# A change to a kernel

A Trainium2 kernel in raw Bass. Each change is traced through the code before it is run; then its result is given, and at the end why.

## The inputs

From the reference program:

~~~python
D_MODEL = 1024
BATCH = 1
SEQ = 512
DEPTH = 2
DEC_BATCH = 8
DEC_SEQ = 16
PAST_LEN = 1024
CHUNK = 64
N_MIXERS = 2
N_ATTN = (DEPTH + 1) // 2
N_GMLP = DEPTH // 2
N_HEADS = 8
HEAD_DIM = D_MODEL // N_HEADS
N_KV_HEADS = 2
ROPE_FRAC_DIV = 4
ROPE_THETA = 500000.0
N_IDX_HEADS = 8
IDX_DIM = 64
TOPK_MAX = 256
Q_BLOCK = 128
O_Q = N_HEADS * HEAD_DIM
O_K = O_Q + N_KV_HEADS * HEAD_DIM
O_V = O_K + N_KV_HEADS * HEAD_DIM
O_QI = O_V + N_IDX_HEADS * IDX_DIM
O_KI = O_QI + IDX_DIM
ATTN_PROJ = O_KI + N_IDX_HEADS
D_GM = D_MODEL
GM_GROUPS = 8
GM_CHUNK = 128
D_FF = 2816
CONV_W = 3
PLE_DIM = 256
EPS = 1e-6
NEG_INF = -1e30
kernel_name = 'hybrid_dsa_gmlp_streaming_step'
_drawn_inputs = setup_inputs
def setup_inputs(seed: int = 0) -> dict:
    key = jax.random.key(seed)
    ks = jax.random.split(key, 32)
    f32 = jnp.float32
    def nrm(k, shape, scale):
        return jax.random.normal(k, shape, f32) * scale
    def gain(k, shape):
        return 1.0 + 0.05 * jax.random.normal(k, shape, f32)
    return {
        'x_prompt': nrm(ks[0], (BATCH, SEQ, D_MODEL), 1.0),
        'x_sample': nrm(ks[1], (DEC_BATCH, DEC_SEQ, D_MODEL), 1.0),
        'cache_k': nrm(ks[2], (N_ATTN, DEC_BATCH, PAST_LEN, N_KV_HEADS, HEAD_DIM), 1.0),
        'cache_v': nrm(ks[3], (N_ATTN, DEC_BATCH, PAST_LEN, N_KV_HEADS, HEAD_DIM), 1.0),
        'cache_kidx': nrm(ks[4], (N_ATTN, DEC_BATCH, PAST_LEN, IDX_DIM), 1.0),
        'state_ffn_conv': nrm(ks[5], (DEPTH, DEC_BATCH, CONV_W - 1, 2 * D_FF), 1.0),
        'p_prompt': nrm(ks[6], (DEPTH, BATCH, SEQ, PLE_DIM), 1.0),
        'p_sample': nrm(ks[7], (DEPTH, DEC_BATCH, DEC_SEQ, PLE_DIM), 1.0),
        'norm_mix': gain(ks[8], (DEPTH, D_MODEL)),
        'attn_w_in': nrm(ks[9], (N_ATTN, D_MODEL, ATTN_PROJ), D_MODEL ** -0.5),
        'attn_q_norm': gain(ks[10], (N_ATTN, HEAD_DIM)),
        'attn_k_norm': gain(ks[11], (N_ATTN, HEAD_DIM)),
        'attn_w_out': nrm(ks[12], (N_ATTN, N_HEADS * HEAD_DIM, D_MODEL), (N_HEADS * HEAD_DIM) ** -0.5),
        'gmlp_w_in': nrm(ks[13], (N_GMLP, D_MODEL, 2 * D_GM), D_MODEL ** -0.5),
        'gmlp_v_norm': gain(ks[14], (N_GMLP, D_GM)),
        'gmlp_w_spatial': nrm(ks[15], (N_GMLP, GM_GROUPS, GM_CHUNK, GM_CHUNK), GM_CHUNK ** -0.5),
        'gmlp_b_spatial': gain(ks[16], (N_GMLP, GM_GROUPS, GM_CHUNK)),
        'gmlp_w_out': nrm(ks[17], (N_GMLP, D_GM, D_MODEL), D_GM ** -0.5),
        'norm_ffn': gain(ks[18], (DEPTH, D_MODEL)),
        'ffn_w_up': nrm(ks[19], (DEPTH, D_MODEL, 2 * D_FF), D_MODEL ** -0.5),
        'ffn_conv_w': nrm(ks[20], (DEPTH, CONV_W, 2 * D_FF), CONV_W ** -0.5),
        'ffn_conv_b': nrm(ks[21], (DEPTH, 2 * D_FF), 0.01),
        'ffn_w_down': nrm(ks[22], (DEPTH, D_FF, D_MODEL), D_FF ** -0.5),
        'norm_ple': gain(ks[23], (DEPTH, D_MODEL)),
        'ple_w_gate': nrm(ks[24], (DEPTH, D_MODEL, D_MODEL), D_MODEL ** -0.5),
        'ple_w_proj': nrm(ks[25], (DEPTH, PLE_DIM, D_MODEL), PLE_DIM ** -0.5),
    }
def setup_inputs(seed=0):
    import zlib
    import numpy as np
    out = dict(_drawn_inputs(seed))
    spreads = {}
    factors = {'attn_q_norm': 6.177, 'ffn_conv_b': 6.374, 'norm_ple': 5.291, 'gmlp_b_spatial': 2.678}
    for name, (base, spread) in spreads.items():
        noise = np.random.default_rng([zlib.crc32(name.encode()), seed]).standard_normal(out[name].shape)
        drawn = base * np.exp(spread * noise) if base else spread * noise
        out[name] = __import__('jax').numpy.asarray(drawn.astype(out[name].dtype))
    for name, factor in factors.items():
        out[name] = (out[name] * factor).astype(out[name].dtype)
    return out
~~~

## The kernel

This version passes the check below. Parts that the changes do not touch are left out, as marked.

~~~python
from contextlib import ExitStack
import concourse.bass as bass
from concourse import mybir
F32, F32R, BF16 = mybir.dt.float32, mybir.dt.float32r, mybir.dt.bfloat16
ACT = mybir.ActivationFunctionType
ALU = mybir.AluOpType
AX = mybir.AxisListType.X
P = 128
D = 1024
KC = D // P
TP, NB, TQ = 512, 8, 16
TS = NB * TQ
T = TP + TS
# ... lines 14 to 41 left out
def counts(keys):
    return {k: n + 1 for n, k in enumerate(keys)}
def phases():
    out = [("qkv", [KC] * 9), ("attn_out", [KC] * 4)]
    for l in range(2):
        if l:
            out += [("gmlp_v", [KC] * 4), ("gmlp_u", [KC] * 4), ("gmlp_out", [KC] * 4)]
        for q, n in enumerate(PARTS):
            out += [(f"up{l}{q}", [KC] * n), (f"down{l}{q}", [n] * 4)]
        out.append((f"ple{l}", [PC] + [KC] * 4))
    return out
PH = phases()
UNITS = [(name, i, k) for name, ks in PH for i, k in enumerate(ks)]
BASE = {}
for _n, (_name, _i, _k) in enumerate(UNITS):
# ... lines 57 to 69 left out
OPERANDS = ["mix0", "attn", "ffn0", "ple0", "mix1", "gate", "ffn1", "ple1"]
NORMS = ["mix0", "ffn0", "ple0", "mix1", "ffn1", "ple1"]
def bass_hybrid_step(nc, weights, xT_in, pT_in, gains_in, qkgain_in, rope_in, ident_in, onehot_in, qeq_in,
                     keyT_in, val_in, kidxT_in, pastT_in, convw_in, vgain_in, spat_in, spat_s_in, sbias_in,
                     yT_out, k_out, v_out, ki_out, gv_out, conv_out):
    with ExitStack() as ctx:
        def sb(name, shape, dt=F32, stack=ctx):
            return stack.enter_context(nc.sbuf_tensor(name, shape, dt))
        def sem(name):
            return ctx.enter_context(nc.semaphore(name))
        with ExitStack() as oh:
            onehot = sb("onehot", [P, NB * P], BF16, oh)
        with ExitStack() as ix:
# ... lines 83 to 88 left out
            qeq = sb("qeq", [P, TQ], F32, ix)
            found = sb("found", [P, 8], F32, ix)
            guess = sb("guess", [P, 2], mybir.dt.int32, ix)
        xT = sb("xT", [P, KC, T])
        w_raw = [sb(f"w_raw{i}", [P, KC * WU]) for i in range(2)]
        with ExitStack() as ix:
            relu_all = [sb(f"relu_s{i}", [P, KEYS], F32, ix) for i in range(3)] + [relu_last]
            relu_s = [relu_all[0:2], relu_all[2:4]]
            found_eq, found_rank = relu_all[0:2]
        with ExitStack() as ix:
# ... lines 99 to 105 stand in the diff
        ident = sb("ident", [P, P])
        ident_b = sb("ident_b", [P, P], BF16)
        ones = sb("ones", [P, P])
        eps = sb("eps", [P, 1])
        gains = sb("gains", [P, 6, KC])
        convw = sb("convw", [P, 2, 2 * FC, 4])
        pastT = sb("pastT", [P, 2 * FC, 2 * NB])
        tails = sb("tails", [P, 2 * FC, 2 * (NB + 1)])
        rcol = sb("rcol", [P, 8, TT])
        warm = sb("warm", [P, 1])
        at = ExitStack()
        qT = sb("qT", [P, H, T], F32, at)
        kT = sb("kT", [P, G, T], F32, at)
        vtok = sb("vtok", [P, TT, G * P], F32, at)
        qiT = sb("qiT", [P, HI // 2, TP], F32, at)
        q_smp = sb("q_smp", [P, NB, H * TQ], F32, at)
# ... lines 122 to 124 left out
        pj = ExitStack()
# ... lines 126 to 143 left out
        ad = ExitStack()
# ... lines 145 to 152 left out
        with ExitStack() as over:
# ... lines 154 to 161 left out
        with ExitStack() as over:
# ... lines 163 to 168 left out
        with ExitStack() as ff:
# ... lines 170 to 173 left out
        with ExitStack() as pl:
# ... lines 175 to 178 left out
        with ExitStack() as gm:
# ... lines 180 to 183 left out
        with ExitStack() as top:
# ... lines 185 to 197 left out
        psum = ctx.enter_context(nc.psum_tensor("psum", [P, 8, 512], F32))
        flat = psum[:, :, :].rearrange("p b c -> p (b c)")
# ... lines 200 to 203 left out
        by_proj = [u for u, (name, _, k) in enumerate(UNITS) if k == PC]
        by_act = [u for u, (name, _, _) in enumerate(UNITS) if name == "qkv"]
        wide = [u for u, (name, _, _) in enumerate(UNITS) if name == "gmlp_v"]
# ... lines 207 to 210 left out
        up_unit = {(l, off_part[q] + i): FIRST[f"up{l}{q}"] + i
                   for l in range(2) for q, n in enumerate(PARTS) for i in range(n)}
# ... lines 213 to 225 left out
        x_ready, n_x_ready = sem("x_ready"), counts([(s, n) for s in ("mix1", "out") for n in range(KC)])
        squared, n_squared = sem("squared"), counts(norm_keys)
        summed, n_summed = sem("summed"), counts(norm_keys)
        X_LOADS = [(0, 1), (1, 2), (2, 3), (3, 4), (4, 6), (6, 8)]
        W0_PARTS = [(0, 2), (2, 4), (4, 8)]
        s_x = [sem(f"s_x{i}") for i in range(len(X_LOADS))]
        x_load = {n: s_x[i] for i, (n0, n1) in enumerate(X_LOADS) for n in range(n0, n1)}
        s_gain = sem("s_gain")
        s_const = sem("s_const")
        s_const_pool = sem("s_const_pool")
        col_sum, n_col_sum = sem("col_sum"), counts(["mix0", "mix1"])
        col_ms, n_col_ms = sem("col_ms"), counts(["mix0", "mix1"])
        col_rms, n_col_rms = sem("col_rms"), counts(["mix0", "mix1"])
# ... lines 239 to 244 stand in the diff
        head_rms, n_head_rms = sem("head_rms"), counts(range(Q, V))
        head_inv, n_head_inv = sem("head_inv"), counts(range(Q, V))
        head_normed, n_head_normed = sem("head_normed"), counts(range(Q, V))
        z_done, n_z_done = sem("z_done"), counts(range(V))
        turned, n_turned = sem("turned"), counts([(i, e) for i in range(V) for e in range(1 if i == KI else 2)])
        turned_out, n_turned_out = sem("turned_out"), counts(list(n_turned))
        s_kout = sem("s_kout")
        s_vout = sem("s_vout")
        s_kiout = sem("s_kiout")
        idx_s = [(m, c, r) for m in range(NB // 2) for c in range(3) for r in range(2)]
# ... lines 255 to 336 left out
        def f32(ap):
            return ap.bitcast(F32)
# ... lines 339 to 344 left out
        def score_bank(s):
            if s < S1:
                return psum[:, 2, P:2 * P]
            return psum[:, (s - S1) % 3, 0:P * (att[s][1] + 1)]
        def turned_bank(s):
            if s < S1:
                return psum[:, 5, P:2 * P]
            return psum[:, 3 + (s - S1) % 3, 0:P * (att[s][1] + 1)]
# ... lines 353 to 366 left out
        def _(sp):
# ... lines 368 to 386 left out
            for i, (k0, k1) in enumerate(W0_PARTS):
# ... lines 388 to 434 left out
            for l in range(2):
# ... lines 436 to 438 left out
                first_ple = FIRST[f"ple{l}"]
                for u in range(done, first_ple):
                    if u == FIRST["gmlp_v"] + 2:
                        sp.wait_ge(x_ready, n_x_ready["mix1", KC - 1])
# ... lines 443 to 467 left out
        def index_pe(pe, turn, part_q):
            pe.wait_ge(free_act, n_free_act[INDEX_AFTER, 1])
            pe.wait_ge(turned_out, n_turned_out[KI, 0])
            def samples(m, c, k0, w):
# ... lines 472 to 483 left out
                for r in range(2):
                    rows = slice(DI * r, DI * r + DI)
                    pe.matmul(psum[:, sample_bank(m, c, r), 0:w], qi_two[rows, m, :], kidx_b[m % 2][rows, k0:k0 + w],
                              start=True, stop=True).then_inc(idx_s_ready, 1)
            def sel(m, c, k0, w):
# ... lines 489 to 492 left out
                for r in range(2):
                    k = m // 2 + 2 * r
                    last = pe.matmul(psum[32 * k:32 * k + 32, 4 + c, 0:w], w_sel[:, k, m % 2, :],
# ... lines 496 to 498 left out
            def head_pair(n):
# ... lines 500 to 504 left out
                for half in range(2):
                    j, h = idx_p[2 * n + half]
                    rows, w = slice(DI * half, DI * half + DI), P * (j + 1)
                    pe.matmul(psum[:, pair_bank(n) + half, 0:w], qiT[rows, h // 2, P * j:P * j + P],
# ... lines 509 to 515 left out
            for m in range(NB // 2):
                for c, (k0, w) in enumerate(chunks(KEYS)):
# ... lines 518 to 520 left out
            for c, (k0, w) in enumerate(chunks(KEYS)):
# ... lines 522 to 528 left out
        def attention_pe(pe, open_output):
            pe.wait_ge(free_act, n_free_act[LAST["qkv"], 1])
            pe.wait_ge(turned_out, len(n_turned_out))
            def scores(s):
# ... lines 533 to 550 left out
                for c, (k0, w) in enumerate(chunks(PAST)):
                    pe.matmul(psum[:, c, 0:w], onehot[:, P * a:P * a + P], bias_s[:, k0:k0 + w],
                              start=True, stop=False, skip_group_check=True)
                for c, (k0, w) in enumerate(chunks(KEYS)):
                    if k0 == PAST:
                        pe.wait_ge(exp_done, n_exp_done[s - 1])
                        for g in range(G):
                            pe.matmul(psum[64 * g:64 * g + 64, c, 0:w], onehot[:, P * a + 64 * g:P * a + 64 * g + 64],
                                      bias_s[:, k0:k0 + w], start=True, stop=False, skip_group_check=True)
                    for g in range(G):
                        last = pe.matmul(psum[64 * g:64 * g + 64, c, 0:w],
# ... lines 562 to 579 left out
            def weigh(s):
# ... lines 581 to 584 left out
                o = psum[:, 6 + s % 2, :]
# ... lines 586 to 597 left out
            def turn_rows(s):
                pe.wait_ge(o_scaled, n_o_scaled[s])
                pe.transpose(psum[:, 6 + s % 2, P:2 * P], o_row[s % 2][:, :], ident[:, :]).then_inc(o_turned, 1)
# ... lines 601 to 615 left out
        def _(pe):
# ... lines 617 to 662 left out
            def product_a(u, hi, lo, ready=None):
# ... lines 664 to 668 left out
                for j, tiles in enumerate((range(4), (4,))):
# ... lines 670 to 674 left out
                    if ready and j == 0:
                        for k in range(KC):
# ... lines 677 to 681 left out
                            for t in tiles:
                                out = psum[:, t // 2, WU * (t % 2):WU * (t % 2) + w]
                                for n, (x, ww) in enumerate(((hi, wh), (hi, wl), (lo, wh))):
# ... lines 685 to 691 left out
                    for t in tiles:
                        out = psum[:, 2 * j + t % 4 // 2, WU * (t % 2):WU * (t % 2) + w]
                        for k in range(KC):
                            for n, (x, ww) in enumerate(((hi, wh), (hi, wl), (lo, wh))):
# ... lines 696 to 701 left out
            def product_v(u, ready):
# ... lines 703 to 705 left out
                if u == wide[1]:
                    for k in range(KC // 2, KC):
                        ready(k)
                    col_stats("mix1")
                    row_stats("mix1")
                def part(t, k):
                    for n, (x, ww) in enumerate(((a_hi, wh), (a_hi, wl), (a_lo, wh))):
                        last = pe.matmul(psum[:, V_BANK[t], :].rearrange("p (a c) -> p a c", a=2),
# ... lines 714 to 716 left out
                if u == wide[0]:
                    for k in range(KC // 2):
                        ready(k)
                        for t in range(TT):
                            if k == 0 and V_BANK[t] < 4:
                                free(u, V_BANK[t] // 2)
                            last = part(t, k)
                    last.then_inc(product, 1)
                    return
                for t in range(TT):
                    if u == wide[2]:
                        pe.wait_ge(free_act, n_free_act[wide_end[0], t])
                    for k in range(KC // 2):
                        last = part(t, k)
# ... lines 731 to 734 left out
            def part_q(n):
# ... lines 736 to 742 left out
                out = psum[:, t // 2, WU * (t % 2):WU * (t % 2) + WU]
                for k in ((0, 1, 2), (3, 4, 5), (6, 7))[third]:
                    for i, (x, ww) in enumerate(((a_hi_0, wh), (a_hi_0, wl), (a_lo_0, wh))):
# ... lines 746 to 749 left out
            def product_ki(u, hi, lo):
# ... lines 751 to 753 left out
                for k in range(KC):
                    if k == 3:
                        pe.wait_ge(s_const, 16 * 5)
                        pe.wait_ge(s_const_pool, 2)
                        pe.transpose(psum[:, 5, P:2 * P], qkgain[:, 0, :], ident[:, :])
                        col_stats("mix0")
                    for n, (w, x) in enumerate(((wh, hi), (wh, lo), (wl, hi))):
                        for i in range(2):
                            last = pe.matmul(psum[0:WKI, 6 + i, 0:T // 2], w[:, k, :], x[:, k, i * T // 2:(i + 1) * T // 2],
                                             start=(k == 0 and n == 0), stop=(k == KC - 1 and n == 2))
                last.then_inc(product, 1)
            def turn_ki():
                u = KI
                pe.wait_ge(free_act, n_free_act[u, 0])
                for t in range(TT):
                    last = pe.transpose(psum[:, 3, WKI * t:WKI * t + WKI], z_ki[0:WKI, P * t:P * t + P],
# ... lines 770 to 772 left out
            def product_proj(u, l):
                wh = w_hi(u)[:, 0:PC * D].rearrange("p (k c) -> p k c", k=PC)
                wl = w_lo(u)[:, 0:PC * D].rearrange("p (k c) -> p k c", k=PC)
                lower_part(pe, u)
                pe.wait_ge(p_lo_ready, n_p_lo_ready[l])
                for c in range(KC):
                    if c < 2:
                        free(u, c)
                    else:
                        pe.wait_ge(proj_ready, n_proj_ready[l, c - 2])
                    for k in range(PC):
                        for n, (w, x) in enumerate(((wh, p_hi), (wh, p_lo), (wl, p_hi))):
                            for t0, t1 in ((0, SPLIT), (SPLIT, T)):
                                last = pe.matmul(tokens(c % 2, t0, t1), w[:, k, P * c:P * c + P], x[:, k, t0:t1],
# ... lines 787 to 796 stand in the diff
                for t in range(TT):
                    last = pe.matmul(psum[:, 5, t:t + 1], square_sum[:, P * t:P * t + P], ones[:, 0:1],
                                     start=True, stop=True)
                last.then_inc(col_sum, 1)
            def turn(i, e):
                if (i, e) not in n_turned:
                    return
                pe.wait_ge(z_done, n_z_done[i])
                before = [k for k in n_turned if k[1] == e and k[0] < i]
                if i == e == 0:
                    pe.wait_ge(col_ms, n_col_ms["mix0"])
# ... lines 808 to 818 left out
            def extra(u, j):
                name, i, _ = UNITS[u]
                if name == "qkv" and i == KI + 1 and j == 0:
# ... lines 822 to 824 left out
                    pe.transpose(psum[:, 7, 0:P], w_rows[:, :], ident[:, :]).then_inc(w_rows_turned, 1)
# ... lines 826 to 828 left out
                if name in ("up00", "up10") and i == 0 and j == 0:
                    row_stats(f"ffn{name[2]}")
# ... lines 831 to 836 left out
            def mix(n):
                if n == 0:
                    pe.wait_ge(row_rms, n_row_rms["mix1"])
# ... lines 840 to 851 left out
            for _ in range(AHEAD):
                pe.matmul(psum[:, 6, 0:P], ones[:, :], ones[:, :], start=True, stop=True)
# ... lines 854 to 864 left out
            for l in range(2):
                if l:
                    for i in range(4):
                        product_v(FIRST["gmlp_v"] + i, operand("mix1"))
# ... lines 869 to 872 left out
                for q, n in enumerate(PARTS):
                    for i in range(n):
                        product_b(FIRST[f"up{l}{q}"] + i, up_two[l],
                                  operand(f"ffn{l}") if q == i == 0 else None)
# ... lines 877 to 879 left out
                product_proj(FIRST[f"ple{l}"], l)
                row_stats(f"ple{l}")
                for i in range(4):
                    product_b(FIRST[f"ple{l}"] + 1 + i, up_two[l], operand(f"ple{l}") if i == 0 else None)
        def index_act(act, turn_out, take_q, split_hi, take_scores):
            def relu_pair(i):
                for n in (2 * i, 2 * i + 1):
# ... lines 887 to 890 left out
                    act.activation(relu_p[n % 2][:, 0:w_p], psum[:, pair_bank(i) + n % 2, 0:w_p], ACT.Relu, scale=DI ** -0.5)\
# ... lines 892 to 896 left out
            for m in range(NB // 2):
                for c, (k0, w) in enumerate(chunks(KEYS)):
# ... lines 899 to 901 left out
                    act.activation(relu_s[m % 2][0][:, k0:k0 + w], psum[:, sample_bank(m, c, 0), 0:w], ACT.Relu,
                                   scale=DI ** -0.5).then_inc(relu_s_act, 1)
                    if (m, c) == (1, 1):
                        split_hi(BESIDE + 1)
# ... lines 906 to 913 left out
        def attention_act(act, split_hi):
            after_projection(act)
            def turn_out_probs(s):
# ... lines 917 to 920 left out
                if kind == "p":
                    w = a + 1
                    src = turned_bank(s).rearrange("p (i r) -> p i r", r=P)
                    act.activation(probsT[s % 2][:, 0:w, :], src, ACT.Copy).then_inc(pt_taken, 1)
                else:
                    act.activation(probsT[s % 2][:, 0:8, :], flat[:, 1536:2560].rearrange("p (i r) -> p i r", r=P), ACT.Copy)
                    act.activation(probsT[s % 2][0:TQ, 8, :], flat[0:TQ, 2560:2688], ACT.Copy).then_inc(pt_taken, 1)
            def take_out(s):
# ... lines 929 to 934 left out
                o = psum[:, 6 + s % 2, 0:P]
                act.wait_ge(sum_inverse, n_sum_inverse[s])
                act.activation(o_row[s % 2][:, :], o, ACT.Copy, scale=stat[:, 3, s:s + 1]).then_inc(o_scaled, 1)
            def take_turned(s):
                kind, a, h = att[s]
                act.wait_ge(o_turned, n_o_turned[s])
                o = psum[:, 6 + s % 2, P:2 * P]
                if kind == "p":
                    act.activation(qT[:, h, P * a:P * a + P], o, ACT.Copy).then_inc(out_taken, 1)
                else:
                    act.activation(qT[:, :, TP + TQ * a:TP + TQ * a + TQ], o.rearrange("p (h q) -> p h q", q=TQ), ACT.Copy)\
                       .then_inc(out_taken, 1)
            for s in range(NA + 3):
# ... lines 948 to 951 left out
                    act.wait_ge(neg_max, n_neg_max[s])
                    if s >= 2:
                        act.wait_ge(pt_ready, n_pt_ready[s - 2])
                    act.activation(probs[s % 2][:, 0:w], src, ACT.Exp, bias=stat[:, 1, s:s + 1],
                                   accum_out=stat[:, 2, s:s + 1]).then_inc(exp_done, 1)
                if s == S1 - 3:
                    split_hi(FIRST["attn_out"])
                if 1 <= s <= NA:
                    turn_out_probs(s - 1)
                if s >= 3:
# ... lines 962 to 969 stand in the diff
                    root_col("mix1")
                    root_row("mix1")
                    act.activation(warm[:, :], eps[:, :], ACT.Gelu_apprx_tanh)
                    act.wait_ge(col_inv, n_col_inv["mix1"])
                    act.wait_ge(summed, n_summed["mix1", KC - 1])
                split_hi(u + 1)
                if u not in wide_end:
                    continue
                for t in range(TT):
                    act.wait_ge(product, n_product[u, t])
                    c = 2 * WU * (i // 2)
                    act.activation(v_tok[:, t, c:c + 2 * WU], psum[:, V_BANK[t], :], ACT.Gelu_apprx_tanh,
                                   scale=rcol[:, 4, t:t + 1]).then_inc(free_act, 1)
                    if i == 3:
                        act.wait_ge(free_act, n_free_act[u, t])
                        if t:
                            act.wait_ge(v_sq, n_v_sq[t - 1])
                        act.activation(junk, v_tok[:, t, :], ACT.Square, accum_out=rcol[:, 5, t:t + 1]).then_inc(v_sq, 1)
            act.wait_ge(v_sq, len(n_v_sq))
            act.activation(rcol[:, 6, :], rcol[:, 5, :], ACT.Sqrt, bias=eps[:, 0:1], scale=1.0 / D).then_inc(v_rms, 1)
            for i in range(4):
                split_hi(FIRST["gmlp_u"] + i + 1)
                for n in (2 * i, 2 * i + 1):
                    act.wait_ge(free_dve, n_free_dve[FIRST["gmlp_u"] + i, n % 2])
                    act.activation(u_act[:, :], u_act[:, :], ACT.Gelu_apprx_tanh).then_inc(u_gelu, 1)
                    act.wait_ge(gated, n_gated[n])
                    operand_hi("gate", n, g_hi, u_act[:, :])
            for i in range(4):
                split_hi(FIRST["gmlp_out"] + i + 1)
                for n in (2 * i, 2 * i + 1):
                    act.wait_ge(free_dve, n_free_dve[FIRST["gmlp_out"] + i, n % 2])
                    operand_hi("ffn1", n, a_hi, xT[:, n, :], 4)
                    square_x("ffn1", n)
        @block.scalar
        def _(act):
            act.dma_start(gains[:, :, :], gains_in).then_inc(s_gain, 16)
            act.wait_ge(s_const_pool, 2)
            act.activation(warm[:, :], eps[:, :], ACT.Copy)
            def split_hi(u):
                if u >= NU:
                    return
                n = (OFFSET[u + 1] - OFFSET[u]) // P
                act.wait_ge(w_loaded[u % 2], 16 * loads_until(u))
                if u >= 2:
                    act.wait_ge(product, n_product[u - 2, products_of[u - 2] - 1])
                act.activation(w_hi(u)[:, 0:n], w_raw[u % 2][:, 0:n], ACT.Copy).then_inc(w_hi_ready, 1)
            def operand_hi(stage, n, dst, src, gain=None):
                act.activation(dst[:, n, :], src, ACT.Copy, scale=1.0 if gain is None else gains[:, gain, n:n + 1])\
                   .then_inc(op_hi, 1)
            def square_x(norm, n):
                k = norm_keys.index((norm, n))
# ... lines 1021 to 1026 stand in the diff
                               bias=eps[:, 0:1], scale=1.0 / D).then_inc(row_rms, 1)
            def root_col(norm):
                act.wait_ge(col_ms, n_col_ms[norm])
                act.activation(rcol[:, 1, :], rcol[:, 0, :], ACT.Sqrt).then_inc(col_rms, 1)
            act.wait_ge(s_gain, 16)
            for n in range(KC):
                act.wait_ge(x_load[n], 16)
                operand_hi("mix0", n, a_hi_0, xT[:, n, :], 0)
                if n in (0, 1, 3):
                    part = min(n, 2)
                    k0, k1 = W0_PARTS[part]
                    cols = slice(WU * k0, WU * k1)
                    act.wait_ge(s_w0[part] if part < 2 else w_loaded[0], 16)
                    act.activation(w_hi(0)[:, cols], w_raw[0][:, cols], ACT.Copy).then_inc(w0_hi if part < 2 else w_hi_ready, 1)
                if n >= 4:
                    square_x("mix0", n - 4)
            split_hi(1)
            for n in range(KC - 4, KC):
# ... lines 1045 to 1050 stand in the diff
                    for h in range(2):
                        last = act.activation(head_sq[:, :], z[i % 2][:, t, P * h:P * h + P], ACT.Square,
                                              accum_out=hstat[:, 0, 2 * t + h:2 * t + h + 1])
                        last.then_inc(head_sum, 1)
                        heads_summed[0] += 1
                        act.wait_ge(head_sum, heads_summed[0])
            heads_summed = [0]
            def take_q(g):
                i = BESIDE
                if g == 0:
                    act.wait_ge(turned, n_turned[i - 2, 0])
                    act.wait_ge(s_kiout, 32)
                act.wait_ge(product, n_product[i, g])
                for t in GROUPS[g]:
                    last = act.activation(z[i % 2][:, t, :], psum[:, t // 2, WU * (t % 2):WU * (t % 2) + WU],
                                          ACT.Copy, scale=rcol[:, 4, t:t + 1])
                last.then_inc(free_act, 1)
            def project(i):
                if 2 <= i < V and i != BESIDE:
                    split_hi(i + 1)
                if i == 0:
                    split_hi(2)
                    root_col("mix0")
# ... lines 1074 to 1077 left out
                if i == KI:
                    act.wait_ge(product, n_product[i, 0])
                    act.activation(halves(z_ki[0:WKI, :]), psum[0:WKI, 6:8, 0:T // 2], ACT.Copy).then_inc(free_act, 1)
                    act.wait_ge(product, n_product[i, 1])
                    for t in range(TT):
                        last = act.activation(dst[:, t, 0:WKI], psum[:, 3, WKI * t:WKI * t + WKI], ACT.Copy,
# ... lines 1084 to 1088 left out
                for j, tiles in enumerate((range(4), (4,))):
# ... lines 1090 to 1094 left out
                    for t in tiles:
                        last = act.activation(dst[:, t, :],
                                              psum[:, 2 * j + t % 4 // 2, WU * (t % 2):WU * (t % 2) + WU],
                                              ACT.Copy, scale=rcol[:, 4, t:t + 1])
# ... lines 1099 to 1110 left out
                if Q <= i < V:
                    act.wait_ge(head_sum, heads_summed[0])
                    act.wait_ge(head_inv, n_head_inv[i])
                    for t in range(TT):
                        for h in range(2):
                            zh = z[i % 2][:, t, P * h:P * h + P]
                            last = act.activation(zh, zh, ACT.Copy, scale=hstat[:, 2, 2 * t + h:2 * t + h + 1])
                    last.then_inc(head_normed, 1)
            def turn_out(i, e):
                if (i, e) in n_turned:
                    act.wait_ge(turned, n_turned[i, e])
                    src = flat[:, 2048 + 1024 * e:2048 + 1024 * e + T]
                    if Q <= i < KU:
# ... lines 1124 to 1126 left out
                        act.activation(qT[:, h, 0:TP], src[:, 0:TP], ACT.Copy, scale=q_scale[:, 0:1])
                        last = act.activation(q_smp[:, :, TQ * h:TQ * h + TQ], seqs(src[:, TP:T]), ACT.Copy,
                                              scale=q_scale[:, 0:1])
                    elif i == KU:
                        last = act.activation(kT[:, e, :], src, ACT.Copy)
                    elif i in QI:
                        pair = i + e
                        act.activation(qiT[:, pair, :], src[:, 0:TP], ACT.Copy)
                        for half in range(2):
                            a, c = DI * half, DI * half + TQ * pair
                            for r in range(2):
                                last = act.activation(qi_two[DI * r:DI * r + DI, :, c:c + TQ],
                                                      src[a:a + DI, TP + 64 * r:TP + 64 * r + 64]
                                                      .rearrange("p (m q) -> p m q", q=TQ), ACT.Copy)
                    else:
                        last = act.activation(kiT[:, :], src, ACT.Copy)
                    last.then_inc(turned_out, 1)
            for i in range(9):
                if i == V:
                    act.activation(warm[:, :], eps[:, :], ACT.Exp)
                project(i)
                if i == INDEX_AFTER:
                    index_act(act, turn_out, take_q, split_hi, lambda: take_scores_act(act))
            attention_act(act, split_hi)
            for i in range(4):
                split_hi(FIRST["attn_out"] + i + 1)
                for n in (2 * i, 2 * i + 1):
                    act.wait_ge(free_dve, n_free_dve[FIRST["attn_out"] + i, n % 2])
                    operand_hi("ffn0", n, g_hi, xT[:, n, :], 1)
# ... lines 1156 to 1165 stand in the diff
                        ci, co = conv_in[c % 2], conv[c % 2]
                        act.wait_ge(pads, n_pads[l, c])
                        if c >= 2:
                            act.wait_ge(h_ready, n_h_ready[l, c - 2])
                        for j in range(2):
                            act.wait_ge(free_dve, n_free_dve[FIRST[f"up{l}{q}"] + i, j])
                            ch = j * FC + c
                            act.activation(co[j][:, :], ci[j][:, 2:2 + CW], ACT.Identity,
                                           bias=convw[:, l, ch, 3:4], scale=convw[:, l, ch, 2:3])\
                               .then_inc(conv0, 1)
# ... lines 1176 to 1184 left out
                        act.activation(hid_hi[l][:, i, :], hidden[:, :], ACT.Copy).then_inc(h_hi, 1)
                    for i in range(4):
                        split_hi(FIRST[f"down{l}{q}"] + i + 1)
                        if q == len(PARTS) - 1:
                            if i == 2:
                                act.wait_ge(s_p, 16 * (l + 1))
                                act.activation(p_hi[:, :, :], p_raw[:, :, :], ACT.Copy).then_inc(p_hi_ready, 1)
                            for n in (2 * i, 2 * i + 1):
                                act.wait_ge(free_dve, n_free_dve[FIRST[f"down{l}{q}"] + i, n % 2])
                                square_x(f"ple{l}", n)
                                if n == 0:
                                    act.wait_ge(product, n_product[LAST[f"up{l}{q}"], 1])
                                operand_hi(f"ple{l}", n, up_hi[l], xT[:, n, :], 2 if l == 0 else 5)
                def take_proj(n):
                    act.wait_ge(product, n_product[FIRST[f"ple{l}"], n])
                    act.activation(proj_of[l][:, n, :], tokens(n % 2), ACT.Copy).then_inc(proj_ready, 1)
# ... lines 1201 to 1206 stand in the diff
                for i in range(4):
                    u = FIRST[f"ple{l}"] + 1 + i
                    split_hi(u + 1)
                    for j in range(2):
                        act.wait_ge(free_dve, n_free_dve[u, j])
                        act.activation(gate[:, j, :], gate[:, j, :], ACT.Sigmoid).then_inc(gate_done, 1)
                    if l == 0:
                        for n in (2 * i, 2 * i + 1):
                            act.wait_ge(x_ready, n_x_ready["mix1", n])
                            square_x("mix1", n)
                            operand_hi("mix1", n, a_hi, xT[:, n, :], 3)
# ... lines 1218 to 1296 left out
        def _(dve):
# ... lines 1298 to 1302 left out
            def split_lo(u):
# ... lines 1304 to 1307 left out
                dve.tensor_tensor(w_lo(u)[:, 0:n], w_raw[u % 2][:, 0:n], f32(w_hi(u)[:, 0:n]), ALU.subtract)\
                   .then_inc(w_lo_ready, 1)
            def operand_lo(stage, n, hi, lo, src, gain=None):
                dve.wait_ge(op_hi, n_op_hi[stage, n])
                dve.scalar_tensor_tensor(out=lo[:, n, :], in0=src, scalar=1.0 if gain is None else gains[:, gain, n:n + 1],
                                         in1=f32(hi[:, n, :]), op0=ALU.mult, op1=ALU.subtract).then_inc(op_lo, 1)
            def inverse_col(norm):
                dve.wait_ge(col_sum, n_col_sum[norm])
                dve.tensor_scalar(rcol[:, 0, :], psum[:, 5, 0:TT], 1.0 / D, EPS, ALU.mult, ALU.add).then_inc(col_ms, 1)
                dve.wait_ge(col_rms, n_col_rms[norm])
                link(dve.reciprocal(rcol[:, 2, :], rcol[:, 1, :]))
                link(dve.tensor_tensor(rcol[:, 3, :], rcol[:, 2, :], rcol[:, 2, :], ALU.mult))
# ... lines 1320 to 1325 stand in the diff
            def add_square(n):
                dve.wait_ge(squared, n_squared["mix0", n])
                if n == 0:
                    dve.tensor_copy(square_sum[:, :], square[:, 0, :]).then_inc(summed, 1)
                else:
                    dve.wait_ge(summed, n_summed["mix0", n - 1])
                    dve.tensor_tensor(square_sum[:, :], square_sum[:, :], square[:, n % 2, :], ALU.add).then_inc(summed, 1)
            dve.wait_ge(s_gain, 16)
            for n in range(KC):
                dve.wait_ge(x_load[n], 16)
                operand_lo("mix0", n, a_hi_0, a_lo_0, xT[:, n, :], 0)
                if n in (0, 1, 3):
                    part = min(n, 2)
                    k0, k1 = W0_PARTS[part]
                    cols = slice(WU * k0, WU * k1)
                    if part < 2:
                        dve.wait_ge(w0_hi, part + 1)
                    else:
                        dve.wait_ge(w_hi_ready, n_w_hi_ready[0])
                    dve.tensor_tensor(w_lo(0)[:, cols], w_raw[0][:, cols], f32(w_hi(0)[:, cols]), ALU.subtract)\
                       .then_inc(w0_lo if part < 2 else w_lo_ready, 1)
# ... lines 1347 to 1350 left out
            def rotate(zz, heads, width, half, tab, tables=None):
# ... lines 1352 to 1365 left out
                dve.tensor_tensor(x1, tmp[0], tmp[1], ALU.subtract)
# ... lines 1367 to 1390 left out
            def project(i):
                if 2 <= i < V and i != BESIDE and i + 1 not in by_pool:
                    split_lo(i + 1)
                if i == 0:
# ... lines 1395 to 1397 left out
                    link(dve.tensor_scalar(q_scale[:, :], psum[:, 5, P:P + 1], SCALE, None, ALU.mult))
                    dve.memset(q_scale[0:32, :], SCALE).then_inc(q_scale_ready, 1)
                if i == INDEX_AFTER:
                    dve.wait_ge(w_rows_turned, n_w_rows_turned[0])
                    dve.wait_ge(pool_zero, n_pool_zero["w_sel"])
                    for par in range(2):
                        last = dve.tensor_copy(w_sel[:, :, par, TQ * par:TQ * par + TQ],
                                               psum[:, 7, 0:P].rearrange("p (k e q) -> p k e q", e=2, q=TQ)[:, :, par, :])
# ... lines 1406 to 1449 left out
            def index_dve():
                for n in range(2 * PAIRS_AHEAD):
                    sum_heads(n)
                for m in range(NB // 2):
                    for c, (k0, w) in enumerate(chunks(KEYS)):
# ... lines 1455 to 1457 left out
                        dve.tensor_scalar(relu_s[m % 2][1][:, k0:k0 + w], psum[:, sample_bank(m, c, 1), 0:w],
# ... lines 1459 to 1480 left out
                return dve.tensor_tensor(dst[:, SPLIT:T], dst[:, SPLIT:T], rest[:, j, :], ALU.add)
            def add_product(u, j, n):
                dve.wait_ge(product, n_product[u, j])
                link(dve.tensor_tensor(xT[:, n, SPLIT:T], beside(j), xT[:, n, SPLIT:T], ALU.add))
                dve.tensor_tensor(xT[:, n, :], tokens(j), xT[:, n, :], ALU.add).then_inc(free_dve, 1)
            for i in range(4):
                split_lo(FIRST["attn_out"] + i + 1)
                for j in range(2):
                    add_product(FIRST["attn_out"] + i, j, 2 * i + j)
                for n in (2 * i, 2 * i + 1):
# ... lines 1491 to 1496 stand in the diff
                            inverse_row("mix1")
                        split_lo(FIRST["gmlp_v"] + i + 1)
                    dve.wait_ge(v_rms, n_v_rms[0])
                    link(dve.reciprocal(rcol[:, 7, :], rcol[:, 6, :]))
                    dve.wait_ge(s_vgain, 16)
                    for t in range(TT):
                        dve.scalar_tensor_tensor(out=v_tok[:, t, :], in0=v_tok[:, t, :], scalar=rcol[:, 7, t:t + 1],
                                                 in1=vgain[:, :], op0=ALU.mult, op1=ALU.mult).then_inc(v_norm, 1)
                    for i in range(4):
                        u = FIRST["gmlp_u"] + i
# ... lines 1507 to 1525 left out
                            dve.wait_ge(u_gelu, n_u_gelu[n])
                            dve.tensor_tensor(u_act[:, :], u_act[:, :], mixed[:, :], ALU.mult).then_inc(gated, 1)
                            operand_lo("gate", n, g_hi, g_lo, u_act[:, :])
                    for i in range(4):
                        split_lo(FIRST["gmlp_out"] + i + 1)
                        for j in range(2):
                            add_product(FIRST["gmlp_out"] + i, j, 2 * i + j)
                        for n in (2 * i, 2 * i + 1):
                            operand_lo("ffn1", n, a_hi, a_lo, xT[:, n, :], 4)
                for q, np_ in enumerate(PARTS):
# ... lines 1536 to 1541 stand in the diff
                        ci, co = conv_in[c % 2], conv[c % 2]
                        if c >= 2:
                            dve.wait_ge(tail, n_tail[l, c - 2])
                        dve.wait_ge(pads, n_pads[l, c])
                        for j in range(2):
                            dve.wait_ge(product, n_product[u, j])
                            link(dve.tensor_copy(rest[:, j, :], beside(j)))
                            dve.tensor_tensor(ci[j][:, 2:2 + SPLIT], tokens(j, 0, SPLIT), inv_rms[:, 0:SPLIT], ALU.mult)
                            link(dve.tensor_tensor(rest[:, j, :], tokens(j, SPLIT, T), rest[:, j, :], ALU.add))
                            dve.tensor_tensor(ci[j][:, 2 + SPLIT:2 + TP], rest[:, j, 0:TP - SPLIT], inv_rms[:, SPLIT:TP], ALU.mult)
                            dve.tensor_tensor(padded18(ci[j]), seqs(rest[:, j, TP - SPLIT:]), seqs(inv_rms[:, TP:T]),
# ... lines 1553 to 1568 left out
                        dve.tensor_tensor(hid_lo[l][:, i, :], hidden[:, :], f32(hid_hi[l][:, i, :]), ALU.subtract).then_inc(h_lo, 1)
                    for i in range(4):
                        u = FIRST[f"down{l}{q}"] + i
                        split_lo(u + 1)
                        final = q == len(PARTS) - 1
                        if final and i == 2:
                            dve.wait_ge(p_hi_ready, n_p_hi_ready[l])
                            dve.tensor_tensor(p_lo[:, :, :], p_raw[:, :, :], f32(p_hi[:, :, :]), ALU.subtract)\
                               .then_inc(p_lo_ready, 1)
                        for j in range(2):
                            add_product(u, j, 2 * i + j)
                        if final:
# ... lines 1581 to 1586 stand in the diff
                    split_lo(u + 1)
                    for j in range(2):
                        dve.wait_ge(product, n_product[u, j])
                        if i:
                            dve.wait_ge(x_ready, n_x_ready["mix1" if l == 0 else "out", 2 * i - 2 + j])
                        times_inv(gate[:, j, :], j).then_inc(free_dve, 1)
                    for j in range(2):
                        n = 2 * i + j
                        dve.wait_ge(gate_done, n_gate_done[l, n])
                        if n == 0:
# ... lines 1597 to 1599 left out
                    if l == 0:
                        for n in (2 * i, 2 * i + 1):
                            operand_lo("mix1", n, a_hi, a_lo, xT[:, n, :], 3)
# ... lines 1603 to 1619 left out
        def _(pool):
            pool.memset(ones[:, :], 1.0).then_inc(s_const_pool, 1)
            pool.memset(eps[:, :], EPS).then_inc(s_const_pool, 1)
            def add_squares(norm):
                for n in range(KC):
                    k = norm_keys.index((norm, n))
                    pool.wait_ge(squared, n_squared[norm_keys[k]])
                    if k:
                        pool.wait_ge(summed, n_summed[norm_keys[k - 1]])
                    if n == 0:
                        i = NORMS.index(norm)
# ... lines 1631 to 1635 left out
                        ins = pool.tensor_copy(square_sum[:, :], square[:, k % 2, :])
                    else:
                        ins = pool.tensor_tensor(square_sum[:, :], square_sum[:, :], square[:, k % 2, :], ALU.add)
                    ins.then_inc(summed, 1)
            for u in by_pool:
                n = (OFFSET[u + 1] - OFFSET[u]) // P
                pool.wait_ge(w_hi_ready, n_w_hi_ready[u])
                pool.tensor_tensor(w_lo(u)[:, 0:n], w_raw[u % 2][:, 0:n], f32(w_hi(u)[:, 0:n]), ALU.subtract)\
# ... lines 1644 to 1646 left out
            for m, (tab, half) in enumerate(((0, 0), (16, 1), (0, 1), (16, 0))):
# ... lines 1648 to 1677 left out
            for l in range(2):
# ... lines 1679 to 1702 left out
                add_squares(f"ple{l}")
                if l == 0:
                    add_squares("mix1")
# ... lines 1706 to 1769 left out
    data = {
        "weights": weights,
        "xT": chunked(both(a["x_prompt"], a["x_sample"])),
        "pT": np.stack([chunked(both(a["p_prompt"][l], a["p_sample"][l])) for l in range(2)], axis=1),
        "gains": gains.reshape(6, KC, P).transpose(2, 0, 1),
        "qkgain": np.broadcast_to(np.stack([a["attn_q_norm"][0], a["attn_k_norm"][0]])[None], (P, 2, P)),
# ... lines 1776 to 1810 left out
~~~

## The check

Each version is built for the chip and then run in the instruction-level simulator with its race detector on. The run must end, and the outputs must be finite and agree with the reference within bounds. A version can fail by a data race, a semaphore race, a deadlock, NaN or inf, wrong values, a read of memory that it has not written, or a refusal by the build. The simulator fills memory that was never written with NaN and refuses most reads of bytes that still belong to an earlier tile.

## Change 1, to the kernel above

~~~diff
--- before.py
+++ after.py
@@ -99,7 +99,11 @@
             sb("found_room", [P, 2 * KEYS], F32, ix)
             bias_p0 = sb("bias_p0", [P, P], BF16, ix)
             stat = sb("stat", [P, 4, 40], F32, ix)
-        square = sb("square", [P, 2, T])
+        with ExitStack() as sq:
+            square = sb("square", [P, 2, T], F32, sq)
+        sum_two = sb("sum_two", [P, 2, T], F32R)
+        sum_hi, sum_lo = sum_two[:, 0, :], sum_two[:, 1, :]
+        ones_r = sb("ones_r", [P, P], F32R)
         square_sum = sb("square_sum", [P, T])
         rms = sb("rms", [P, T])
         inv_rms = sb("inv_rms", [P, T])
@@ -239,6 +243,8 @@
         col_inv, n_col_inv = sem("col_inv"), counts(["mix0", "mix1"])
         row_norms = [s for s in NORMS if s != "mix0"]
         row_sum, n_row_sum = sem("row_sum"), counts(row_norms)
+        sum_hi_ready, n_sum_hi_ready = sem("sum_hi_ready"), counts(row_norms)
+        sum_lo_ready, n_sum_lo_ready = sem("sum_lo_ready"), counts(row_norms)
         row_rms, n_row_rms = sem("row_rms"), counts(row_norms)
         chain = sem("dve_chain")
         head_sum = sem("head_sum")
@@ -787,10 +793,11 @@
                                                  start=(k == 0 and n == 0), stop=(k == PC - 1 and n == 2))
                     last.then_inc(product, 1)
             def row_stats(norm):
-                pe.wait_ge(summed, n_summed[norm, KC - 1])
+                pe.wait_ge(sum_lo_ready, n_sum_lo_ready[norm])
                 for i in range(2):
-                    last = pe.matmul(psum[:, 6 + i, 0:T // 2], ones[:, :], square_sum[:, i * T // 2:(i + 1) * T // 2],
-                                     start=True, stop=True)
+                    for n, part in enumerate((sum_hi, sum_lo)):
+                        last = pe.matmul(psum[:, 6 + i, 0:T // 2], ones_r[:, :],
+                                         part[:, i * T // 2:(i + 1) * T // 2], start=(n == 0), stop=(n == 1))
                 last.then_inc(row_sum, 1)
             def col_stats(norm):
                 pe.wait_ge(summed, n_summed[norm, KC - 1])
@@ -962,8 +969,9 @@
                     take_turned(s - 3)
                 if 2 <= s < NA + 2:
                     take_out(s - 2)
-        def gated_mlp_act(act, split_hi, root_col, root_row, operand_hi, square_x):
+        def gated_mlp_act(act, split_hi, upper_sum, root_col, root_row, operand_hi, square_x):
             junk = square[:, :, :].rearrange("p a t -> p (a t)")[:, 0:D]
+            upper_sum("mix1")
             for i in range(4):
                 u = FIRST["gmlp_v"] + i
                 if i == 1:
@@ -1021,6 +1029,9 @@
                 if k >= 2:
                     act.wait_ge(summed, n_summed[norm_keys[k - 2]])
                 act.activation(square[:, k % 2, :], xT[:, n, :], ACT.Square).then_inc(squared, 1)
+            def upper_sum(norm):
+                act.wait_ge(summed, n_summed[norm, KC - 1])
+                act.activation(sum_hi, square_sum[:, :], ACT.Copy).then_inc(sum_hi_ready, 1)
             def root_row(norm):
                 act.wait_ge(row_sum, n_row_sum[norm])
                 act.activation(rms[:, :].rearrange("p (a t) -> p a t", a=2), psum[:, 6:8, 0:T // 2], ACT.Sqrt,
@@ -1045,6 +1056,7 @@
                 square_x("mix0", n)
             act.wait_ge(s_const_pool, 2)
             act.wait_ge(s_const, 16 * 4)
+            act.activation(ones_r[:, :], ones[:, :], ACT.Copy)
             act.activation(ident_b[:, :], ident[:, :], ACT.Copy).then_inc(s_const, 16)
             def head_squares(i, tiles):
                 for t in tiles:
@@ -1156,10 +1168,12 @@
                     square_x("ffn0", n)
             for l in range(2):
                 if l:
-                    gated_mlp_act(act, split_hi, root_col, root_row, operand_hi, square_x)
+                    gated_mlp_act(act, split_hi, upper_sum, root_col, root_row, operand_hi, square_x)
                 for q, np_ in enumerate(PARTS):
                     for i in range(np_):
                         c = off_part[q] + i
+                        if q == i == 0:
+                            upper_sum(f"ffn{l}")
                         split_hi(FIRST[f"up{l}{q}"] + i + 1)
                         if q == i == 0:
                             root_row(f"ffn{l}")
@@ -1201,6 +1215,7 @@
                 take_proj(0)
                 take_proj(1)
                 split_hi(FIRST[f"ple{l}"] + 1)
+                upper_sum(f"ple{l}")
                 for n in range(2, KC):
                     take_proj(n)
                 root_row(f"ple{l}")
@@ -1320,6 +1335,9 @@
                 link(dve.tensor_tensor(rcol[:, 3, :], rcol[:, 3, :], rcol[:, 0, :], ALU.mult))
                 link(dve.tensor_scalar(rcol[:, 3, :], rcol[:, 3, :], -0.5, 1.5, ALU.mult, ALU.add))
                 dve.tensor_tensor(rcol[:, 4, :], rcol[:, 2, :], rcol[:, 3, :], ALU.mult).then_inc(col_inv, 1)
+            def lower_sum(norm):
+                dve.wait_ge(sum_hi_ready, n_sum_hi_ready[norm])
+                dve.tensor_tensor(sum_lo, square_sum[:, :], f32(sum_hi), ALU.subtract).then_inc(sum_lo_ready, 1)
             def inverse_row(norm):
                 dve.wait_ge(row_rms, n_row_rms[norm])
                 link(dve.reciprocal(inv_rms[:, :], rms[:, :]))
@@ -1491,6 +1509,7 @@
                     operand_lo("ffn0", n, g_hi, g_lo, xT[:, n, :], 1)
             for l in range(2):
                 if l:
+                    lower_sum("mix1")
                     for i in range(4):
                         if i == 1:
                             inverse_col("mix1")
@@ -1536,6 +1555,8 @@
                     for i in range(np_):
                         c = off_part[q] + i
                         u = FIRST[f"up{l}{q}"] + i
+                        if q == i == 0:
+                            lower_sum(f"ffn{l}")
                         split_lo(u + 1)
                         if q == i == 0:
                             inverse_row(f"ffn{l}")
@@ -1581,6 +1602,7 @@
                             for n in (2 * i, 2 * i + 1):
                                 operand_lo(f"ple{l}", n, up_hi[l], up_lo[l], xT[:, n, :], 2 if l == 0 else 5)
                 split_lo(FIRST[f"ple{l}"] + 1)
+                lower_sum(f"ple{l}")
                 inverse_row(f"ple{l}")
                 for i in range(4):
                     u = FIRST[f"ple{l}"] + 1 + i
~~~

### Trace

1. The hunks in order.
 - Allocation: `square` goes into a stack `sq` that closes at once; then come `sum_two` [P,2,T] F32R, its halves `sum_hi` and `sum_lo`, `ones_r` [P,P] F32R, and then `square_sum`, `rms`, `inv_rms`.
 - Semaphores: `sum_hi_ready` and `sum_lo_ready`, counted over `row_norms`.
 - `row_stats`: waits for `sum_lo_ready`; two F32R matmuls per bank into banks 6 and 7.
 - ACT: `gated_mlp_act` takes `upper_sum` and calls it for mix1. `upper_sum` is defined. `ones_r` is copied from `ones` during setup. `upper_sum` is also called before up-part 0 and in the ple phase.
 - DVE: `lower_sum` is defined, and called before the gmlp_v loop, before up-part 0 and in the ple phase.

2. `sum_two` over `square`. After `sq` closes, `sum_two` takes the same 2·640·4 = 5120 bytes. `sum_hi` lies on slot 0 and `sum_lo` on slot 1. Is a square still unread when `sum_hi` is written? `act.wait_ge(summed, n_summed[norm, KC - 1])` comes after Pool's eighth addition, so both slots have been consumed. DVE follows through `sum_hi_ready`.

3. Can a later square overwrite the halves before PE reads them?
 - ffn0: ACT runs `upper_sum`, `split_hi`, then `root_row`, which waits for `row_sum`. The next `square_x` comes after that.
 - ple0: `root_row` precedes the loop holding `square_x("mix1", n)`.
 - mix1: `root_row("mix1")` runs at i == 1; `junk` is written only at i == 3.
 - `row_sum` follows the last matmul, PE had waited for `sum_lo_ready`, and DVE had by then read `sum_hi`. These reuses are ordered.

4. Deadlock for ffn0. ACT waits for `summed` before `split_hi(up00+1)`. PE calls `row_stats` in `extra` at i == 0, j == 0, which needs only unit up00, split during attn_out. DVE's `lower_sum` stands before its own `split_lo(up00+1)`, and needs ACT only. No cycle appears in the printed lines. Pool's lines 1679 to 1702 are left out.

5. Deadlock for ple and mix1.
 - In ple, ACT takes projections 0 and 1, then waits for Pool's ple sum, whose squares ACT made during the last down part. PE may pause at c = 4 on `proj_ready`, but Pool does not need PE's projection here.
 - For mix1, `upper_sum` waits for squares finished in the ple0 loop. Unit wide[0] was split by the ple0 loop's last `split_hi(u + 1)`. PE reaches `row_stats("mix1")` in wide[1], while ACT's `split_hi(wide[1])` follows `upper_sum` without needing PE's row sum. The chain runs forward.

6. Operands of the matmuls. `sum_hi` is written by ACT and `sum_lo` by DVE, both to F32R outputs; `ones_r` likewise. N is 320, so one output takes 1280 bytes of a 2 KiB bank. For each i, n = 0 has start and n = 1 has stop, with no matmul between, matching the PSUM flag rule in the Trainium skill (PSUM — Partial Sum Buffer). hi + lo restores nearly all of the fp32 sum.

7. Who writes `ones_r` before its first read? `act.activation(ones_r[:, :], ones[:, :], ACT.Copy)` runs once, after `act.wait_ge(s_const_pool, 2)`. PE first reads it for ffn0, much later; ACT's queue is strict FIFO and `sum_hi_ready` comes later on it. The initial write is ordered. The open question is whether those bytes stay intact from setup to ffn0.

8. Place the bytes. Lines 92 and 93 allocate `xT` and `w_raw`; line 94 opens a temporary stack at offset B, holding three `relu_s` tensors, and closes it. Line 98 opens another at the same B, holding the unassigned spacer `found_room`, then `bias_p0` and `stat`, and closes it. Then `square` starts at B.
 With KEYS = 1024 + 16 = 1040, implied by the `k0 == PAST` chunk and its `TQ` remainder:
 - `relu_all[0]` B+0 to B+4160, `relu_all[1]` B+4160 to B+8320, `relu_all[2]` B+8320 to B+12480.
 - Before: `square` B+0 to 5120, `square_sum` 5120 to 7680, `rms` 7680 to 10240.
 - After: `sum_two` 0 to 5120, `ones_r` 5120 to 5632, `square_sum` 5632 to 8192, `rms` 8192 to 10752.
 `square`, `square_sum`, `rms` and `inv_rms` tolerate that overlay because each norm rewrites them. `ones_r` is a constant written once, and it falls inside `relu_all[1]`, columns (5120 − 4160)/4 = 240 to 368.

9. Is `relu_all[1]` written between setup and ffn0? `relu_s = [relu_all[0:2], relu_all[2:4]]`, so `relu_s[0][1]` is `relu_all[1]`. In `index_dve`, for m = 0 and m = 2, `dve.tensor_scalar(relu_s[m % 2][1][:, k0:k0 + w], psum[:, sample_bank(m, c, 1), 0:w],` covers chunks up to 1040 columns, 240 to 368 included. `found_rank` is the same tensor, used in left-out lines. The index phase runs after qkv unit `INDEX_AFTER`, after the setup copy. No later line rewrites `ones_r`: the only write shown in the diff is the one in setup. `ones` itself is allocated further along, past `ident_b`, and was the operand the old matmul used.

10. Is that overwrite a race? PE's index work waits for `turned_out`, which ACT raises after the setup copy; DVE's relu write consumes PE's scores. PE's `row_stats("ffn0")` comes behind DVE's `lower_sum`, later in DVE's queue. The accesses are ordered, simply with the wrong bytes. The bytes were also written, so nothing unwritten is read.

11. What does PE compute? For ffn0 the stationary operand is leftover scores or rank data, not ones. Output row m becomes Σ over partitions of leftover[k, m]·square_sum[k, t], different for every m. `root_row` takes sqrt(that/1024 + eps), `inverse_row` inverts it, and every row norm from ffn0 to ple1 uses it. If the leftovers are nonnegative, as relu output and counts would be, the result is finite. Negative leftovers could make sqrt return NaN; the final contents depend on lines left out.

12. Remaining places. `upper_sum` adds no buffer beyond those traced. Total growth is 512 bytes, and the full sum cannot be formed from the printed lines. Pool's reuse of `square_sum` against DVE's `lower_sum` read is ordered by Pool's wait for `squared`: ACT makes the next norm's squares after `root_row` has waited for `row_sum`, and PE had waited for `sum_lo_ready`.

13. Weighing. The clobbered `ones_r` is met on every schedule and is ordered, so neither a race nor a hang should precede it. The likely result is finite but wrong normalisation; NaN through a negative sum is the second possibility. The forecast is wrong values, first arising at `row_stats("ffn0")`.

Verdict before the run: it gives wrong values (chance of passing: 7 in 100).

### Result

The version read memory that it had not written, or went out of bounds.

~~~text
RuntimeError: Attempt to read data for sbuf tensor ones_r (id: 28) accessed memory that's potentially conflicting with
  - relu_s1 (line 77, 
~~~

## Trying a fix

Steps 8 and 9 found it: `ones_r` lies inside `relu_all[1]`, the message's `relu_s1`. The refused read is likely the one in `row_stats("ffn0")`; the cut message hides any further conflicts. The constant needs bytes beyond all the relu overlays, such as those beside `ones`.

~~~diff
--- before.py
+++ after.py
@@ -104,5 +104,4 @@
         sum_two = sb("sum_two", [P, 2, T], F32R)
         sum_hi, sum_lo = sum_two[:, 0, :], sum_two[:, 1, :]
-        ones_r = sb("ones_r", [P, P], F32R)
         square_sum = sb("square_sum", [P, T])
         rms = sb("rms", [P, T])
@@ -111,4 +110,5 @@
         ident_b = sb("ident_b", [P, P], BF16)
         ones = sb("ones", [P, P])
+        ones_r = sb("ones_r", [P, P], F32R)
         eps = sb("eps", [P, 1])
         gains = sb("gains", [P, 6, KC])
~~~

`square_sum`, `rms` and `inv_rms` return to their old offsets and end at B+12800, past the relu end at B+12480, so `ones_r` beside `ones` survives the index phase. The total stays that of the failing version, which was built. The refused read may have hidden a later fault: the F32R sums still have to meet the bounds. Passing is the likely outcome. Chance of passing: 88 in 100.

The patched version passed the check.

The run confirms that the moved `ones_r` keeps its bytes, that the version fits and that its outputs meet the bounds; the patched version was not run on a chip. The patch cures the fault. It adds no wait and gives up no part of the change, only the placement of 512 bytes over the relu tensors. The printed code shows no other constant to mend.

## Why change 1 failed

The deciding rule is in the check's text: the simulator refuses most reads of bytes that still belong to an earlier tile. Having been written does not make such bytes readable through another tensor.

Before the change the matmul took `ones`, which lies past the three relu tensors, and `square`, `square_sum`, `rms` and `inv_rms` were rewritten for each norm.

By the code's order a chip would be harmed (not run): the matmul would use leftover score or rank data as its ones, and the row norms would be wrong.

The trace in hindsight. Steps 8 and 9 hold and reached the cause. Step 10 stopped short at "The bytes were also written, so nothing unwritten is read." It tested only the NaN half of the rule and left out who owns the bytes. The overlap already computed was enough to predict a refusal at the read.

Step 11 then followed values that the simulator never produced, and step 13 ranked wrong values first and NaN second without ranking the refusal at all.

Step 12 found Pool's reuse of `square_sum` ordered; the patched version passed with those lines unchanged.

To carry over. When a tensor is placed in a region that overlays closed tensors, check whether any of those tensors is written on its bytes between its own last write and a later read of those bytes. If so, expect this simulator to refuse that read, as it does most reads of such bytes, by ownership before any wrong value appears. A constant written once at setup is the plainest case.
